# A change to a kernel

A Trainium2 kernel in Tile for eight cores. Each change is traced through the code before it is run; then its result is given, and at the end why.

## The inputs

From the reference program:

~~~python
D_MODEL = 2048
BATCH = 1
SEQ = 512
DEPTH = 1
HEAD_DIM = 64
ATTN_HEADS = 16
ATTN_KV_HEADS = 4
ATTN_GROUP = ATTN_HEADS // ATTN_KV_HEADS
ATTN_WIDTH = ATTN_HEADS * HEAD_DIM
KV_WIDTH = ATTN_KV_HEADS * HEAD_DIM
WINDOW = 128
BLOCK = 128
RWKV_HEADS = 16
RWKV_HEAD_SIZE = 64
RWKV_WIDTH = RWKV_HEADS * RWKV_HEAD_SIZE
DECAY_RANK = 64
ICLR_RANK = 64
VRES_RANK = 32
GATE_RANK = 160
SHIFT_WIDTH = 3 * RWKV_WIDTH + DECAY_RANK + ICLR_RANK + GATE_RANK
FFN_HIDDEN = -(-8 * D_MODEL // (3 * 256)) * 256
IN_SPLITS = (ATTN_WIDTH, KV_WIDTH, KV_WIDTH, SHIFT_WIDTH, D_MODEL, D_MODEL)
N_IN = sum(IN_SPLITS)
NORM_EPS = 1e-5
LNX_EPS = 64e-5
kernel_name = 'hybrid_swa_sink_alibi_rwkv7_gated_swiglu'
_drawn_inputs = setup_float32
def setup_float32(seed: int = 0) -> dict:
    key = jax.random.key(0)
    ks = jax.random.split(key, 32)
    L, D, C = DEPTH, D_MODEL, RWKV_WIDTH
    def nrm(k, shape, scale):
        return jax.random.normal(k, shape, jnp.float32) * scale
    def uni(k, shape, lo, hi):
        return jax.random.uniform(k, shape, jnp.float32, lo, hi)
    return {
        'x': nrm(ks[0], (BATCH, SEQ, D), 1.0),
        'norm_mix': 1.0 + nrm(ks[1], (L, D), 0.02),
        'norm_ffn': 1.0 + nrm(ks[2], (L, D), 0.02),
        'norm_final': 1.0 + nrm(ks[3], (D,), 0.02),
        'w_in': nrm(ks[4], (L, D, N_IN), D ** -0.5),
        'attn_sinks': nrm(ks[5], (L, ATTN_HEADS), 0.5),
        'tshift_mix': uni(ks[6], (L, SHIFT_WIDTH), 0.0, 1.0),
        'decay_up': nrm(ks[7], (L, DECAY_RANK, C), 0.1 * DECAY_RANK ** -0.5),
        'decay_bias': uni(ks[8], (L, C), -5.0, 1.0),
        'iclr_up': nrm(ks[9], (L, ICLR_RANK, C), 0.1 * ICLR_RANK ** -0.5),
        'iclr_bias': nrm(ks[10], (L, C), 0.1),
        'gate_up': nrm(ks[11], (L, GATE_RANK, C), GATE_RANK ** -0.5),
        'k_k': 0.85 + nrm(ks[12], (L, C), 0.05),
        'k_a': 1.0 + nrm(ks[13], (L, C), 0.05),
        'r_k': nrm(ks[14], (L, RWKV_HEADS, RWKV_HEAD_SIZE), 0.1),
        'lnx_w': 1.0 + nrm(ks[15], (L, C), 0.02),
        'lnx_b': nrm(ks[16], (L, C), 0.02),
        'vres_down': nrm(ks[17], (L - 1, D, VRES_RANK), D ** -0.5),
        'vres_mix': uni(ks[18], (L - 1, VRES_RANK), 0.0, 1.0),
        'vres_up': nrm(ks[19], (L - 1, VRES_RANK, C), VRES_RANK ** -0.5),
        'vres_bias': 1.0 + nrm(ks[20], (L - 1, C), 0.1),
        'w_branch_attn': nrm(ks[21], (L, ATTN_WIDTH, D), ATTN_WIDTH ** -0.5),
        'w_branch_rwkv': nrm(ks[22], (L, C, D), C ** -0.5),
        'w_out': nrm(ks[23], (L, D, D), D ** -0.5),
        'ffn_gate': nrm(ks[24], (L, D, FFN_HIDDEN), D ** -0.5),
        'ffn_up': nrm(ks[25], (L, D, FFN_HIDDEN), D ** -0.5),
        'ffn_down': nrm(ks[26], (L, FFN_HIDDEN, D), FFN_HIDDEN ** -0.5),
    }
def setup_float32(seed=0):
    import zlib
    import numpy as np
    out = dict(_drawn_inputs(seed))
    spreads = {}
    factors = {'norm_mix': 4.288,
     'norm_ffn': 13.488,
     'norm_final': 25.405,
     'attn_sinks': 154.244,
     'decay_up': 22.786,
     'iclr_up': 4.41,
     'iclr_bias': 4.307,
     'k_k': 45.403,
     'k_a': 3.442,
     'lnx_w': 64.0,
     'lnx_b': 64.0}
    for name, (base, spread) in spreads.items():
        noise = np.random.default_rng([zlib.crc32(name.encode()), seed]).standard_normal(out[name].shape)
        drawn = base * np.exp(spread * noise) if base else spread * noise
        out[name] = __import__('jax').numpy.asarray(drawn.astype(out[name].dtype))
    for name, factor in factors.items():
        out[name] = (out[name] * factor).astype(out[name].dtype)
    return out
def setup_inputs():
    return {k: jnp.asarray(v).astype(jnp.bfloat16) for k, v in setup_float32(0).items()}
~~~

## The kernel

This version passes the check below. Parts that the changes do not touch are left out, as marked.

~~~python
from collections import deque
from contextlib import ExitStack
import numpy as np
import concourse.bass as bass
import concourse.tile as tile
from concourse import mybir
AF = mybir.ActivationFunctionType
OP = mybir.AluOpType
AX = mybir.AxisListType
BF = mybir.dt.bfloat16
F32 = mybir.dt.float32
I16 = mybir.dt.int16
I32T = mybir.dt.int32
ALL = ("core_a", "core_b", "hbm")
T = 512
D = 2048
RG = [list(range(8))]
CDEC = float(np.exp(-0.5))
SQD = float(np.sqrt(2048.0))
def input_shard_spec():
    col = (None, None, ALL)
    vec = (None, ALL)
    return {
        "decay_up": col, "iclr_up": col, "gate_up": col,
        "decay_bias": vec, "iclr_bias": vec, "k_k": vec, "k_a": vec,
        "lnx_w": vec, "lnx_b": vec, "r_k": (None, ALL, None),
        "attn_sinks": vec,
        "w_branch_attn": col, "w_branch_rwkv": col, "w_out": col,
        "ffn_gate": col, "ffn_up": col, "ffn_down": (None, ALL, None),
    }
# ... lines 31 to 57 left out
def kernel(tc, ins, outs):
    nc = tc.nc
    V, S, G, PE = nc.vector, nc.scalar, nc.gpsimd, nc.tensor
# ... lines 61 to 66 left out
    fl_d = nc.inline_tensor((np.arange(8) > 0).astype(np.float32)[None, :], name="fld")
    pid = nc.sync.partition_id()
    pidv = nc.vector.partition_id()
    es = ExitStack()
    with es:
        cst = es.enter_context(tc.sbuf_pool(name="cst", bufs=1))
# ... lines 73 to 75 left out
        sbe = e1.enter_context(tc.sbuf_pool(name="sbe", bufs=1))
        sb = e1.enter_context(tc.sbuf_pool(name="sb", bufs=1))
# ... lines 78 to 82 left out
        ET = mybir.EngineType
# ... lines 84 to 86 left out
        def mmps(shape=(128, 512), dt=F32):
            return psm.tile(list(shape), dt, name="mm", tag="mm")
        def rwps(shape=(128, 512), dt=F32):
            return psr.tile(list(shape), dt, name="rw", tag="rw")
        def rsqrt(x, n, iters=2):
            y = tny.tile([128, n], F32, name="rq_y%d" % n)
            t_ = tny.tile([128, n], F32, name="rq_t%d" % n)
            V.tensor_scalar(y[:].bitcast(I32T), x[:].bitcast(I32T), -0.5, 1597463007.0, OP.mult, OP.add)
            for _ in range(iters):
                V.scalar_tensor_tensor(t_[:], y[:], -0.5, y[:], OP.mult, OP.mult)
                V.tensor_tensor(t_[:], t_[:], x[:], OP.mult)
                V.scalar_tensor_tensor(y[:], t_[:], 1.5, y[:], OP.add, OP.mult)
            return y
        def rsqrt1(x):
            y = tny.tile([128, 1], F32, name="rq_y1")
            t_ = tny.tile([128, 1], F32, name="rq_t1")
            xh = tny.tile([128, 1], F32, name="rq_h1")
            V.tensor_scalar(y[:].bitcast(I32T), x[:].bitcast(I32T), -0.5, 1597463007.0, OP.mult, OP.add)
            V.tensor_scalar(xh[:], x[:], -0.5, None, OP.mult)
            for _ in range(2):
                V.scalar_tensor_tensor(t_[:], y[:], xh[:], y[:], OP.mult, OP.mult)
                V.scalar_tensor_tensor(y[:], t_[:], 1.5, y[:], OP.add, OP.mult)
            return y
        win = ins["w_in"][0, :, :].rearrange("(k p) n -> p k n", p=128)
        cb = cst.tile([128, cb_np.shape[1]], BF, name="cb")
        hTq = [pj.tile([128, 8, 8, 66], BF, name="hT%d" % i) for i in range(2)]
        w_gb = pj.tile([128, 16, 256], BF, name="w_gb")
        w_ga = pj.tile([128, 16, 256], BF, name="w_ga")
        w_rkv = pj.tile([128, 3, 16, 128], BF, name="w_rkv")
        w_r, w_k, w_v = (w_rkv[:, j, :, :] for j in range(3))
        w_lr = pj.tile([128, 16, 288], BF, name="w_lr", tag="w_lr")
        nc.scalar.dma_start(out=cb[:, 0:128], in_=cb_d[:, 0:128])
        ngx = sb.tile([32, 128], BF, name="ngx")
        nc.scalar.dma_start(out=ngx[0:16, :], in_=ins["norm_mix"][0, :].rearrange("(k p) -> k p", p=128))
        x64 = sb.tile([128, 1024], BF, name="x64", tag="ya4")
        for h in range(2):
            nc.sync.dma_start(out=x64[64 * h:64 * h + 64, :], in_=ins["x"][0, bass.ds(pid * 64, 64), h * 1024:(h + 1) * 1024])
        prev = nc.sync.snap(((pid + 7) % 8) * 64 + 63)
        nc.sync.dma_start(out=ngx[16:32, :], in_=ins["x"][0, bass.ds(prev, 1), :].rearrange("a (k p) -> (a k) p", p=128))
        flag = sb.tile([128, 1], F32, name="flag")
        nc.sync.dma_start(out=flag[:], in_=fl_d[0, bass.ds(pid, 1)].partition_broadcast(128))
        f32c = cst.tile([128, f32_np.shape[1]], F32, name="f32c")
        nc.sync.dma_start(out=f32c[:, 514:578], in_=f32_d[:, 514:578])
        nc.sync.dma_start(out=w_lr[:], in_=win[:, :, 4608:4896])
        prw = sb.tile([16, 128], BF, name="prw")
        G.memset(prw[:], 0.0)
        ts_ = ins["tshift_mix"]
        nc.sync.dma_start(out=prw[3:5, :], in_=ts_[0, 3072:3328].rearrange("(a b) -> a b", a=2))
        nc.sync.dma_start(out=prw[5:6, 0:32], in_=ts_[0:1, 3328:3360])
        for j in range(3):
            nc.sync.dma_start(out=prw[j:j + 1, :], in_=ts_[0:1, bass.ds(pid * 128 + j * 1024, 128)])
        for j, n in ((6, "decay_bias"), (7, "iclr_bias"), (8, "k_k"), (9, "k_a"), (11, "lnx_w"), (12, "lnx_b")):
            nc.sync.dma_start(out=prw[j:j + 1, :], in_=ins[n][0:1, :])
        nc.sync.dma_start(out=prw[10:11, :], in_=ins["r_k"][0:1, :, :].rearrange("a h n -> a (h n)"))
        nc.sync.dma_start(out=prw[13:15, :], in_=ins["norm_ffn"][0, bass.ds(pid * 256, 256)].rearrange("(m p) -> m p", p=128))
        nc.sync.dma_start(out=w_k, in_=win[:, :, bass.ds(pid * 128 + 2560, 128)])
        dup_up = cst.tile([128, 128], BF, name="dup_up")
        nc.sync.dma_start(out=dup_up[0:64, :], in_=ins["decay_up"][0, :, :])
        nc.sync.dma_start(out=dup_up[64:128, :], in_=ins["iclr_up"][0, :, :])
        gup = cst.tile([128, 2, 128], BF, name="gup")
        nc.sync.dma_start(out=gup[:, 0, :], in_=ins["gate_up"][0, 0:128, :])
        nc.sync.dma_start(out=gup[0:32, 1, :], in_=ins["gate_up"][0, 128:160, :])
        warm = sb.tile([128, T], BF, name="warm")
        V.memset(warm[:], 0.0)
        RS = sb.tile([128, T], F32, name="RS")
        onef = sb.tile([128, 128], F32, name="onef")
        V.memset(onef[:], 1.0)
        hsq = [sbe.tile([128, 8, 66], BF, name="hs%d" % i) for i in range(2)]
        for i in range(2):
            G.memset(hsq[i][:, :, 65:66], 0.0)
        lrs = sb.tile([128, 3, 65], F32, name="lrs")
        G.memset(lrs[:], 0.0)
        mk = cst.tile([128, 6, 128], I16, name="mk")
        slope = cst.tile([128, 2], F32, name="slope")
        sinkb = cst.tile([128, 2], BF, name="sinkb")
        gf = cst.tile([128, 256], BF, name="gf")
        I = cb[:, 0:128]
        BO = cb[:, 128:256]
        CEN = cb[:, 256:384]
        ONES = cb[:, 384:512]
        DUP = cb[:, 512:640]
        LOW0 = cb[:, 640:768]
        LV = [cb[:, 768 + 128 * l:896 + 128 * l] for l in range(7)]
        ALI = f32c[:, 0:256]
        B8 = f32c[:, 256:384]
        I32 = f32c[:, 384:512]
        IND32 = f32c[:, 512:514]
        I64x2 = f32c[:, 514:578]
        wps = mmps()
        for i in range(16):
            PE.matmul(wps[:], lhsT=warm[:, 0:128], rhs=warm[:], start=True, stop=True)
        kact = [(k % 2) * 8 + k // 2 for k in range(16)]
        byk = lambda t_: t_.rearrange("p (h k) -> p k h", h=2)
        gmix = cst.tile([128, 8, 2], F32, name="gmix")
        gflat = gmix[:].rearrange("p k h -> p (k h)")
        ngp = mmps((128, 32), BF)
        PE.transpose(ngp[:], ngx[:], I[0:32, 0:32])
        V.tensor_scalar(gmix[:], byk(ngp[:, 0:16]), SQD, None, OP.mult)
        pf = cst.tile([128, 16], F32, name="pf")
        omm = cst.tile([128, 8], F32, name="omm")
        ss2 = cst.tile([128, 2], F32, name="ss2")
        junk = sb.tile([128, 1024], BF, name="junk", tag="ya_all")
        xpv = sb.tile([128, 8, 2], F32, name="xpv")
        S.activation(xpv[:], byk(ngp[:, 16:32]), AF.Copy, scale=flag[:])
        S.activation(junk[:], x64[:], AF.Square, accum_out=ss2[:, 0:1])
        S.activation(junk[:, 0:16], xpv[:].rearrange("p k h -> p (k h)"), AF.Square, accum_out=ss2[:, 1:2])
        for i in range(2):
            tps = rwps((128, 4, 128), BF)
            for k in range(4):
                PE.transpose(tps[:, k, :], x64[:, (4 * i + k) * 128:(4 * i + k + 1) * 128], I)
            V.tensor_tensor(hsq[i][:, :, 1:65], tps[:].rearrange("p k (h t) -> p (k h) t", h=2),
                            gflat[:, 8 * i:8 * i + 8].unsqueeze(2).broadcast_to([128, 8, 64]), OP.mult)
            V.tensor_tensor(hsq[i][:, :, 0], xpv[:, 4 * i:4 * i + 4, :].rearrange("p k h -> p (k h)"), gflat[:, 8 * i:8 * i + 8], OP.mult)
        def allgather(dst, src, pat="R p f -> S p R f", stream=None):
            with tc.collective(replica_groups=RG, shared_outs=[dst], sems=1, stream=stream) as cc:
                (r,) = cc.sems
                inc = cc.remote_dma_broadcast_einops(dst, src, remote_sem=r, repeat=pat)
                cc.wait_inc(r, inc, acquire=[dst])
        for i in range(2):
            allgather(hTq[i][:].rearrange("p r k t -> p r (k t)"), hsq[i][:].rearrange("p k t -> p (k t)"), stream="s%d" % i)
        ssb = sbe.tile([128, 2, 128], F32, name="ssb")
        V.tensor_copy(ssb[:], ss2[:].unsqueeze(2).broadcast_to([128, 2, 128]))
        ssp = mmps((128, 65))
        PE.matmul(ssp[:, 0:1], lhsT=ssb[:, 1, :], rhs=onef[:, 0:1], start=True, stop=True)
        PE.matmul(ssp[:, 1:65], lhsT=ssb[:, 0, :], rhs=I64x2, start=True, stop=True)
        ssi = tny.tile([128, 65], F32, name="ssi")
        V.tensor_scalar(ssi[:], ssp[:], 2048e-5, None, OP.add)
        rsl = rsqrt(ssi, 65)
        RSr = sbe.tile([1, 8, 64], F32, name="RSr")
        allgather(RSr[:], rsl[0:1, 1:65], stream="f0")
        lrp = mmps((128, 3, 65))
        for m, (c0, n) in enumerate(((0, 128), (128, 128), (256, 32))):
            for k in range(16):
# ... lines 220 to 228 left out
        lrd = sbe.tile([128, 3, 64], F32, name="lrd")
# ... lines 230 to 232 left out
        lra = sbe.tile([128, 3, 64], BF, name="lra")
        S.activation(lra[0:64, 0, :], lrd[0:64, 0, :], AF.Tanh)
        V.tensor_copy(lra[64:128, 0, :], lrd[64:128, 0, :])
        lrt = sbe.tile([128, 2, 64], F32, name="lrt")
        S.activation(lrt[:], lrd[:, 1:3, :], AF.Tanh, scale=0.5)
        V.tensor_scalar(lra[:, 1:3, :], lrt[:], 0.5, 0.5, OP.mult, OP.add)
        lrall = sbe.tile([128, 8, 192], BF, name="lrall")
        allgather(lrall[:], lra[:].rearrange("p a b -> p (a b)"), stream="f1")
        lrv = lrall[:].rearrange("p r (a b) -> p r a b", a=3)
        def hold(t_, *src):
            G.tensor_copy(t_, src[0])
        w_qkv = pj.tile([128, 2, 16, 128], BF, name="w_qkv", tag="w_lr")
        w_q = w_qkv[:, 0, :, :]
        w_kv = w_qkv[:, 1, :, :]
        w_b = sp_.tile([128, 2, 8, 256], BF, name="w_b", tag="w_b")
        w_ba, w_br = w_b[:, 0], w_b[:, 1]
        w_o = sp_.tile([128, 16, 256], BF, name="w_o", tag="w_o")
        xmy = sp_.tile([128, 4, 256], BF, name="xmy")
# ... lines 251 to 267 left out
        nc.sync.dma_start(out=w_br, in_=ins["w_branch_rwkv"][0, :, :].rearrange("(k p) n -> p k n", p=128))
        nc.sync.dma_start(out=xmy[:], in_=ins["x"][0, :, bass.ds(pid * 256, 256)].rearrange("(i p) n -> p i n", p=128))
        nc.sync.dma_start(out=w_o[:], in_=ins["w_out"][0, :, :].rearrange("(k p) n -> p k n", p=128))
        SC = []
        for c in range(4):
            t_ = sb.tile([128, 2, 4, 128], BF, name="SC%d" % c)
            G.memset(t_[:, 0, :, :], 0.0)
            SC.append(t_)
        Lp = sb.tile([128, 4, 130], F32, name="Lp", tag="Lp")
        G.memset(Lp[:, :, 0:1], 0.0)
        G.memset(Lp[:, :, 129:130], 0.0)
        MT = [None]
        St = [None]
        for i in range(2):
            t_ = sb.tile([128, 128], BF, name="MT%d" % i)
            G.memset(t_[:], 0.0)
            MT.append(t_)
        for i in range(3):
            t_ = sb.tile([128, 128], BF, name="St%d" % i)
            G.memset(t_[:], 0.0)
            St.append(t_)
        bias = sb.tile([128, 2, 256], F32, name="bias")
        for h in range(2):
            G.tensor_scalar(bias[:, h, :], ALI, slope[:, h:h + 1], None, OP.mult)
        X, XT = [], []
        for g in range(2):
            X.append(wk.tile([128, 4, 128], BF, name="X%d" % g))
            XT.append(wk.tile([128, 4, 128], BF, name="XT%d" % g))
            for t_ in (X[g], XT[g]):
                G.tensor_copy(t_[:], I.unsqueeze(1).broadcast_to([128, 4, 128]))
        rsps = mmps()
        PE.matmul(rsps[:], lhsT=onef[0:1, :], rhs=RSr[:].rearrange("p r t -> p (r t)"), start=True, stop=True)
        S.copy(RS[:], rsps[:])
        RSt = RS[:]
        def hrhs(k):
            return hTq[k // 8][:, :, k % 8, 1:65]
        def proj(w, c0, n=128):
            ps = mmps()
            for k in range(16):
                PE.matmul(ps[0:n, :], lhsT=w[:, kact[k], c0:c0 + n], rhs=hrhs(k), start=(k == 0), stop=(k == 15))
            return ps
        pend = deque()
        def later(n, lhs, rhs, post):
            hold_ = {}
            def one(k):
                if k == 0:
                    hold_["ps"] = mmps()
                PE.matmul(hold_["ps"][:], lhsT=lhs(k), rhs=rhs(k), start=(k == 0), stop=(k == n - 1))
                if k == n - 1:
                    post(hold_["ps"])
            for k in range(n):
                pend.append(lambda k=k: one(k))
        def fill(n):
            for _ in range(n):
                if pend:
                    pend.popleft()()
        def later_proj(w, c0, post):
            later(16, lambda k: w[:, kact[k], c0:c0 + 128], hrhs, post)
        q_sb = sb.tile([128, T], BF, name="q_sb")
        kv_sb = sb.tile([128, T], BF, name="kv_sb")
        k2 = sb.tile([128, T], BF, name="k2")
        vat = sb.tile([128, 4, 64], BF, name="vat")
        ta = sb.tile([128, 2, T], BF, name="ta")
        tb = sb.tile([128, 2, T], BF, name="tb")
        later_proj(w_q, 0, lambda ps: V.scalar_tensor_tensor(q_sb[:], ps[:], 0.125, RSt, OP.mult, OP.mult))
        def kv_post(ps):
            V.tensor_tensor(kv_sb[:], ps[:], RSt, OP.mult)
        later_proj(w_kv, 0, kv_post)
        def gate_post(t_, m):
            def post(ps):
                pr = wk.tile([128, T + 2], F32, name="pr", tag="pr")
                V.tensor_tensor(pr[:, 0:T], ps[:], RSt, OP.mult)
                S.activation(t_[:, m, :], pr[:, 0:T], AF.Tanh, scale=0.5)
            return post
        for t_, w in ((ta, w_ga), (tb, w_gb)):
            for m in range(2):
                later_proj(w, m * 128, gate_post(t_, m))
        f0 = sb.tile([128, 4], F32, name="f0")
        def shift(ps, j, name):
            o = (sb if name == "v_s" else sbe).tile([128, T], BF, name=name)
            pr = wk.tile([128, T + 2], F32, name="pr", tag="pr")
            V.memset(pr[:, 0:2], 0.0)
            V.tensor_tensor(pr[:, 2:514], ps[:], RSt, OP.mult)
            t_ = wk.tile([128, T], F32, name="sht", tag="sht")
            S.activation(t_[:], pr[:, 2:514], AF.Copy, scale=omm[:, j:j + 1])
            V.scalar_tensor_tensor(o[:], pr[:, 1:513], pf[:, j:j + 1], t_[:], OP.mult, OP.add)
            G.tensor_copy(f0[:, j:j + 1], t_[:, 0:1])
            return o
        k_s = shift(proj(w_k, 0), 1, "k_s")
        sq = sbe.tile([128, T], BF, name="sq")
        S.activation(sq[:], k_s[:], AF.Square, scale=pf[:, 8:9])
        r_s = shift(proj(w_r, 0), 0, "r_s")
        n8 = rwps((128, 8))
        for c in range(4):
            PE.matmul(n8[:, 2 * c:2 * c + 2], lhsT=sq[:, c * 128:(c + 1) * 128], rhs=BO[:, 0:128:64], start=True, stop=True)
        nx = tny.tile([128, 8], F32, name="nx")
        V.tensor_scalar(nx[:], n8[:], 1e-24, None, OP.max)
        rn8 = rsqrt(nx, 8)
        rnb = sbe.tile([128, 4, 128], BF, name="rnb")
        V.tensor_copy(rnb[:].rearrange("p c (h d) -> p (c h) d", h=2), rn8[:].unsqueeze(2).broadcast_to([128, 8, 64]))
        zp = rwps()
        PE.matmul(zp[:], lhsT=dup_up[0:64, :], rhs=lrv[0:64, :, 0, :], start=True, stop=True)
        sig = sb.tile([128, T], F32, name="sig", tag="sig")
        S.activation(sig[:], zp[:], AF.Tanh, bias=omm[:, 4:5], scale=0.5)
        V.tensor_scalar(sig[:], sig[:], 0.5, 0.5, OP.mult, OP.add)
        ap_ = rwps()
        PE.matmul(ap_[:], lhsT=dup_up[64:128, :], rhs=lrv[64:128, :, 0, :], start=True, stop=True)
        a_s = sbe.tile([128, T], BF, name="a_s")
        S.activation(a_s[:], ap_[:], AF.Tanh, bias=omm[:, 5:6], scale=0.5)
        S.activation(f0[:, 3:4], ap_[:, 0:1], AF.Tanh, bias=omm[:, 5:6], scale=0.5)
        for c in range(4):
            V.tensor_tensor_scan(Lp[:, c, 1:129], ONES, sig[:, c * 128:(c + 1) * 128], 0.0, OP.mult, OP.add)
        Lc = sbe.tile([128, 4, 130], F32, name="Lc", tag="Lc")
        V.tensor_tensor(Lc[:], Lp[:], Lp[:, :, 64:65].broadcast_to([128, 4, 130]), OP.subtract)
        Ep = sbe.tile([128, 4, 130], BF, name="Ep")
        En = sbe.tile([128, 4, 130], BF, name="En")
        S.activation(Ep[:], Lc[:], AF.Exp, scale=-CDEC)
        S.activation(En[:], Lc[:], AF.Exp, scale=CDEC)
        V.tensor_scalar(a_s[:], a_s[:], 0.5, 0.5, OP.mult, OP.add)
        km = sbe.tile([128, T], BF, name="km")
        V.tensor_scalar(km[:], a_s[:], pf[:, 9:10], omm[:, 3:4], OP.mult, OP.add)
        V.tensor_tensor(km[:], km[:], k_s[:], OP.mult)
        G.tensor_scalar(f0[:, 3:4], f0[:, 3:4], 0.5, 0.5, OP.mult, OP.add)
        G.tensor_scalar(f0[:, 3:4], f0[:, 3:4], pf[:, 9:10], omm[:, 3:4], OP.mult, OP.add)
        G.tensor_tensor(f0[:, 3:4], f0[:, 3:4], f0[:, 1:2], OP.mult)
        G.tensor_tensor(f0[:, 3:4], f0[:, 3:4], f0[:, 0:1], OP.mult)
        v4 = lambda t_: t_[:].rearrange("p (c t) -> p c t", c=4)
        AR = sbe.tile([128, 4, 2, 128], BF, name="AR")
        V.tensor_tensor(AR[:, :, 1, :], v4(r_s), Ep[:, :, 1:129], OP.mult)
        kt = sbe.tile([128, 4, 128], BF, name="kt")
        V.tensor_tensor(kt[:], v4(km), En[:, :, 1:129], OP.mult)
        vps = proj(w_v, 0)
        nn = rwps()
        for c in range(4):
            PE.matmul(nn[:, c * 128:(c + 1) * 128], lhsT=rnb[:, c, :], rhs=I, start=True, stop=True)
        kkn = sbe.tile([128, T], BF, name="kkn")
        V.scalar_tensor_tensor(kkn[:], k_s[:], pf[:, 8:9], nn[:], OP.mult, OP.mult)
        V.scalar_tensor_tensor(AR[:, :, 0, :], v4(kkn), -1.0, Ep[:, :, 0:128], OP.mult, OP.mult)
        be = sbe.tile([128, T], BF, name="be")
        V.tensor_tensor(be[:], kkn[:], a_s[:], OP.mult)
        bt = sbe.tile([128, 4, 128], BF, name="bt")
        V.tensor_tensor(bt[:], v4(be), En[:, :, 1:129], OP.mult)
        gam = sb.tile([128, 4], F32, name="gam")
        V.tensor_tensor(gam[:, 0:3], Lc[:, 0:3, 128], Lp[:, 1:4, 64], OP.add)
        S.activation(gam[:, 0:3], gam[:, 0:3], AF.Exp, scale=-CDEC)
        gp = rwps()
        PE.matmul(gp[:], lhsT=gup[:, 0, :], rhs=lrv[:, :, 1, :], start=True, stop=False)
        PE.matmul(gp[:], lhsT=gup[0:32, 1, :], rhs=lrv[0:32, :, 2, :], start=False, stop=True)
        g_s = sb.tile([128, T], BF, name="g_s")
        S.copy(g_s[:], gp[:])
        fill(24)
        v_s = shift(vps, 2, "v_s")
        rk = sb.tile([128, T], BF, name="rk")
        def tokmaj(src3, name, eng):
            tp = rwps((128, 4, 128), BF)
            for c in range(4):
                PE.transpose(tp[:, c, :], src3[:, c, :], I)
            o = sb.tile([128, 4, 128], BF, name=name)
            eng(o[:], tp[:])
            return o
        sinkf = sb.tile([128, 2], F32, name="sinkf")
        V.tensor_copy(sinkf[:], sinkb[:])
        ya = sb.tile([128, T], BF, name="ya")
        ya_all = sb.tile([128, 8, T], BF, name="ya_all", tag="ya_all")
        Pms = {}
        def attn_kv():
            kd = mmps()
            PE.matmul(kd[:], lhsT=DUP[0:64, :], rhs=kv_sb[0:64, :], start=True, stop=True)
            S.copy(k2[:], kd[:])
            vtp = mmps((128, 4, 64), BF)
            for b in range(4):
                PE.transpose(vtp[:, b, :], kv_sb[64:128, b * 128:(b + 1) * 128], I[64:128, 64:128])
            S.copy(vat[:], vtp[:])
        def attn_scores(b):
            lo = 0 if b else 128
            sc = wk.tile([128, 2, 256], F32, name="sc")
            for h in range(2):
                hp = slice(64 * h, 64 * h + 64)
                ps = mmps((128, 256))
                PE.matmul(ps[:, lo:256], lhsT=q_sb[hp, b * 128:(b + 1) * 128],
                          rhs=k2[hp, (b - 1) * 128 + lo:(b + 1) * 128], start=True, stop=True)
                V.tensor_tensor(sc[:, h, lo:256], ps[:, lo:256], bias[:, h, lo:256], OP.add)
            mx = tny.tile([128, 2], F32, name="mx")
            V.tensor_reduce(mx[:], sc[:, :, lo:256], AX.X, OP.max)
            V.tensor_tensor(mx[:], mx[:], sinkf[:], OP.max)
            nmx = tny.tile([128, 2], F32, name="nmx")
            V.tensor_scalar(nmx[:], mx[:], -1.0, None, OP.mult)
            den = tny.tile([128, 2], F32, name="den")
            Pm = wk.tile([128, 2, 256], BF, name="Pm")
            for h in range(2):
                S.activation(Pm[:, h, lo:256], sc[:, h, lo:256], AF.Exp, bias=nmx[:, h:h + 1], accum_out=den[:, h:h + 1])
            es_ = tny.tile([128, 2], F32, name="es_")
# ... lines 460 to 466 left out
        def attn_pv(b):
# ... lines 468 to 473 left out
            PT = wk.tile([128, 2, 2, 128], BF, name="PT")
# ... lines 475 to 477 left out
            for h in range(2):
# ... lines 479 to 481 left out
                PE.matmul(op_[hp, :], lhsT=vat[:, b, :], rhs=PT[:, h, 1, :], start=(b == 0), stop=True)
            S.copy(ya[:, b * 128:(b + 1) * 128], op_[:])
        ms.close()
        for c in range(4):
            for h in range(2):
                hp = slice(64 * h, 64 * h + 64)
                ps = rwps((128, 4, 128))
                PE.matmul(ps[:, 0:2, :], lhsT=bt[hp, c, :], rhs=AR[hp, c, :, :], start=True, stop=True)
                PE.matmul(ps[:, 2:4, :], lhsT=kt[hp, c, :], rhs=AR[hp, c, :, :], start=True, stop=True)
                if h == 0:
                    V.copy_predicated(SC[c][:, h, :, :], mk[:, 0:4, :], ps[:])
                else:
                    o = SC[c][:, h, :, :]
                    S.copy(o, ps[:])
                    G.affine_select(o[:, 0:3:2, :], o[:, 0:3:2, :], pattern=[[0, 2], [1, 128]], base=0,
                                    channel_multiplier=-1, compare_op=OP.is_gt, fill=0.0)
                    G.affine_select(o[:, 1:4:2, :], o[:, 1:4:2, :], pattern=[[0, 2], [1, 128]], base=0,
                                    channel_multiplier=-1, compare_op=OP.is_ge, fill=0.0)
                fill(1)
        s0 = rwps((1, 2))
        PE.matmul(s0[:], lhsT=f0[:, 3:4], rhs=IND32, start=True, stop=True)
        V.tensor_copy(SC[0][0:1, :, 3, 0], s0[:])
        b4_ = lambda m: m.unsqueeze(1).broadcast_to([128, 4, 128])
        for g in range(2):
            ps = [rwps((128, 2, 128)) for _ in range(2)]
            for h in range(2):
                hp = slice(64 * h, 64 * h + 64)
                for j in range(2):
                    PE.matmul(ps[h][:, j, :], lhsT=AR[hp, 2 * g + j, 0, :], rhs=bt[hp, 2 * g + j, :], start=True, stop=True)
                V.copy_predicated(X[g][:, h:4:2, :], mk[:, 4:5, :].broadcast_to([128, 2, 128]), ps[h][:])
            for j in range(2):
                V.copy_predicated(XT[g][:, 2 * j:2 * j + 2, :], mk[:, 5:6, :].broadcast_to([128, 2, 128]), SC[2 * g + j][:, :, 0, :])
            fill(2)
        NO = {}
        for l in range(1, 7):
            for g in range(2):
                t_ = wk.tile([128, 4, 128], BF, name="NO%d" % g, bufs=3)
                for j in range(2):
                    G.tensor_tensor(t_[:, 2 * j:2 * j + 2, :], SC[2 * g + j][:, :, 0, :], LV[l].unsqueeze(1).broadcast_to([128, 2, 128]), OP.mult)
                NO[l, g] = t_
        btok = tokmaj(bt[:], "btok", S.copy)
        ktok = tokmaj(kt[:], "ktok", S.copy)
        vtok = tokmaj(v4(v_s), "vtok", S.copy)
        AQ = [sb.tile([128, 4, 128], BF, name="AQ%d" % g) for g in range(2)]
        tp = rwps((128, 4, 128), BF)
        for c in range(4):
            PE.transpose(tp[:, c, :], AR[:, c, 0, :], I)
        for g in range(2):
            S.copy(AQ[g][:, :, 0:64], tp[:, 2 * g:2 * g + 2, :].rearrange("p c (h d) -> p (c h) d", h=2))
        for g in range(2):
            ps = rwps((128, 4, 64))
            for j in range(4):
                c, h = 2 * g + j // 2, j % 2
                PE.matmul(ps[:, j, :], lhsT=SC[c][:, h, 2, :], rhs=vtok[:, c, 64 * h:64 * h + 64], start=True, stop=True)
            S.copy(AQ[g][:, :, 64:128], ps[:])
        fill(2)
        attn_kv()
        for l in range(1, 7):
            T1 = []
            for g in range(2):
                ps = rwps((128, 4, 128))
                for j in range(4):
                    PE.matmul(ps[:, j, :], lhsT=NO[l, g][:, j, :], rhs=X[g][:, j, :], start=True, stop=True)
                t_ = wk.tile([128, 4, 128], BF, name="T1%d" % g)
                V.tensor_tensor(t_[:], ps[:], b4_(I), OP.add)
                T1.append(t_)
            fill(3)
            if l == 1:
                V.scalar_tensor_tensor(rk[:], r_s[:], pf[:, 10:11], km[:], OP.mult, OP.mult)
                bps = rwps()
                PE.matmul(bps[:], lhsT=BO, rhs=rk[:], start=True, stop=True)
                bv = sb.tile([128, T], F32, name="bv", tag="sig")
                V.tensor_tensor(bv[:], bps[:], v_s[:], OP.mult)
                V.tensor_scalar(bv[:], bv[:], pf[:, 12:13], None, OP.add)
            if l >= 2 and l < 6:
                attn_scores(l - 2)
            for g in range(2):
                XTn = wk.tile([128, 4, 128], BF, name="XT%d" % g)
                Xn = wk.tile([128, 4, 128], BF, name="X%d" % g)
# ... lines 561 to 574 left out
        PQ = []
        for g in range(2):
# ... lines 577 to 579 left out
            t_ = sb.tile([128, 4, 128], BF, name="PQ%d" % g)
# ... lines 581 to 584 left out
        Gs = sb.tile([128, 3, 64], F32, name="Gs")
# ... lines 586 to 609 left out
        Wt = sb.tile([128, 3, 128], BF, name="Wt")
# ... lines 611 to 619 left out
        yr = sb.tile([128, T], BF, name="yr")
        st = tny.tile([128, 8, 6], F32, name="gn_st")
        mv = tny.tile([128, 8, 2], F32, name="gn_mv")
# ... lines 623 to 636 left out
        ve = tny.tile([128, 8], F32, name="gn_v")
        V.tensor_scalar(ve[:], mv[:, :, 1], 64e-5, None, OP.add)
        yrs = rsqrt(ve, 8)
        nmr = tny.tile([128, 8], F32, name="gn_n")
        V.scalar_tensor_tensor(nmr[:], mv[:, :, 0], -1.0, yrs[:], OP.mult, OP.mult)
        fill(1000)
        xT = sp_.tile([128, 2, T], F32, name="xT")
# ... lines 644 to 648 left out
        ma = sb.tile([128, 2, T], F32, name="ma", tag="ya4")
# ... lines 650 to 654 left out
        for g in range(2):
            yn = wk.tile([128, 4, 64], BF, name="yn")
# ... lines 657 to 666 left out
        for g in range(2):
            cs = slice(g * 256, (g + 1) * 256)
            yb = wk.tile([128, 256], F32, name="yb")
# ... lines 670 to 676 left out
        w_u345 = fw.tile([128, 16, 640], BF, name="w_u345")
        yr_all = [fw.tile([128, 8, 256], BF, name="yr_all%d" % g) for g in range(2)]
        w_u01 = fw.tile([128, 16, 512], BF, name="w_u01")
        w_u2 = fw.tile([128, 16, 256], BF, name="w_u2")
# ... lines 681 to 691 left out
        for g in range(2):
            t_ = sp_.tile([128, 2, 256], BF, name="mg%d" % g)
            gs = slice(g * 256, (g + 1) * 256)
            for m in range(2):
# ... lines 696 to 698 left out
                mb = wk.tile([128, 256], F32, name="mb", tag="sht")
# ... lines 700 to 703 left out
        sb = es.enter_context(tc.sbuf_pool(name="sb2", bufs=1, reuse_waits="tile"))
        wk = es.enter_context(tc.sbuf_pool(name="wk2", bufs=2, reuse_waits="tile"))
        mg_all = []
        for g in range(2):
            t_ = sb.tile([128, 8, 512], BF, name="mg_all%d" % g)
# ... lines 709 to 714 left out
        def wout_mm(g, m, ps, k0, k1):
            for k in range(k0, k1):
                PE.matmul(ps[:], lhsT=w_o[:, k, m * 128:(m + 1) * 128], rhs=mg_all[g][:, k, :], start=(k == 0), stop=(k == 15))
        def wout_post(g, m, ps):
            V.scalar_tensor_tensor(x2s[g][:, m, :], ps[:], 0.5, xT[:, m, g * 256:(g + 1) * 256], OP.mult, OP.add)
            V.tensor_scalar(xgs[g][:, m, :], x2s[g][:, m, :], pf[:, 13 + m:14 + m], None, OP.mult)
            S.activation(x2sq[g][:, m, :], x2s[g][:, m, :], AF.Square)
        def xg_gather(g):
# ... lines 723 to 725 left out
            ssr = sb.tile([1, 256], F32, name="ssr%d" % g)
            S.copy(ssr[:], sp[:])
            xga = sb.tile([128, 8, 512], BF, name="xg_all%d" % g)
            ss_all = sb.tile([8, 256], F32, name="ss_all%d" % g)
# ... lines 730 to 736 left out
        def residual(i):
            tp = rwps((128, 256))
            for m in range(2):
                PE.transpose(tp[:, m * 128:(m + 1) * 128], x2s[i // 2][:, m, (i % 2) * 128:(i % 2 + 1) * 128], I32)
            x2tok = sb.tile([128, 256], F32, name="x2tok%d" % i)
            S.copy(x2tok[:], tp[:])
            x2toks.append(x2tok)
        xgs, x2sq = [], []
        for g in range(2):
            x2s.append(sb.tile([128, 2, 256], F32, name="x2_%d" % g))
            xgs.append(sb.tile([128, 2, 256], BF, name="xg_%d" % g))
            x2sq.append(sb.tile([128, 2, 256], BF, name="x2sq%d" % g))
# ... lines 749 to 765 left out
        def ffn_scales(g):
            s4 = rwps((128, 2))
            for i in range(2):
                PE.matmul(s4[:, i:i + 1], lhsT=s4sb[g][:, i * 128:(i + 1) * 128], rhs=IND32[0:8, 0:1], start=True, stop=True)
            s4s = tny.tile([128, 2], F32, name="s4s")
            V.tensor_scalar(s4s[:], s4[:], 2048e-5, None, OP.add)
            rs4 = rsqrt(s4s, 2)
            rs4b = sb.tile([128, 2, 128], F32, name="rs4b%d" % g)
            V.tensor_copy(rs4b[:], rs4[:].unsqueeze(2).broadcast_to([128, 2, 128]))
            return rs4b
        def ffn_scales2(g, rs4b):
            sp = rwps((128, 256))
            for i in range(2):
                PE.matmul(sp[:, i * 128:(i + 1) * 128], lhsT=rs4b[:, i, :], rhs=I32, start=True, stop=True)
            rsu = sb.tile([128, 256], F32, name="rsu%d" % g)
            rsg = sb.tile([128, 256], F32, name="rsg%d" % g)
            V.tensor_scalar(rsg[:], sp[:], SQD * 0.5, None, OP.mult)
            V.tensor_scalar(rsu[:], sp[:], SQD, None, OP.mult)
            return rsg, rsu
        G.tensor_copy(w_u345[0:1, 0, 0:640:320], xg_all[0][0:1, 0, 0:2])
# ... lines 786 to 789 left out
        wd = sb.tile([128, 6, D], BF, name="wd")
        G.memset(wd[64:128, 5, :], 0.0)
        G.tensor_copy(wd[0:1, :, 0:1], xg_all[1][0:1, 0:6, 0:1])
        for j in range(5):
            nc.sync.dma_start(out=wd[:, j, :], in_=ins["ffn_down"][0, j * 128:(j + 1) * 128, :])
        nc.sync.dma_start(out=wd[0:64, 5, :], in_=ins["ffn_down"][0, 640:704, :])
        for t_i in range(16):
            nc.sync.dma_start(out=gf[t_i * 8:(t_i + 1) * 8, :], in_=ins["norm_final"][:].rearrange("(c f) -> c f", c=8))
        def glu(hid, sc_, pg, pu, gp_, up_, n, j):
            rsg, rsu = sc_
            g2 = wk.tile([128, 256], F32, name="g2", tag="g2")
            th = wk.tile([128, 256], F32, name="th", tag="th")
            u2 = wk.tile([128, 256], F32, name="u2", tag="u2")
            V.tensor_tensor(g2[0:n, :], pg[gp_, :], rsg[gp_, :], OP.mult)
            S.activation(th[0:n, :], g2[0:n, :], AF.Tanh)
            V.tensor_tensor(u2[0:n, :], pu[up_, :], rsu[up_, :], OP.mult)
            V.scalar_tensor_tensor(g2[0:n, :], th[0:n, :], 1.0, g2[0:n, :], OP.add, OP.mult)
            V.tensor_tensor(hid[0:n, j, :], g2[0:n, :], u2[0:n, :], OP.mult)
        fos = {}
        def down(hid, i, mid=None):
            snd = wk.tile([128, D], BF, name="snd", tag="snd")
            il = i % 2
            for n in range(4):
                if n == 3 and mid:
                    mid()
                ps = mmps()
                for j in range(6):
                    PE.matmul(ps[:], lhsT=hid[:, j, il * 128:(il + 1) * 128], rhs=wd[:, j, n * 512:(n + 1) * 512],
# ... lines 818 to 824 left out
            rcv = wk.tile([128, 8, 256], BF, name="rcv", tag="rcv")
# ... lines 826 to 829 left out
        def final_a(i, rcv):
            ps = rwps((128, 256))
            for r in range(8):
                PE.matmul(ps[:], lhsT=I, rhs=rcv[:, r, :], start=(r == 0), stop=(r == 7))
            fj = wk.tile([128, 256], F32, name="fj", tag="u2")
            fs = wk.tile([128, 1], F32, name="fs", tag="fs")
            S.activation(fj[:], ps[:], AF.Square, accum_out=fs[:])
            fos[i] = (ps, fs)
        def final_b(i):
            ps, fs = fos.pop(i)
            ps2 = rwps((128, 1))
            PE.matmul(ps2[:], lhsT=B8, rhs=fs[:], start=True, stop=True)
            fr = wk.tile([128, 1], F32, name="fr", tag="fr")
            V.tensor_scalar(fr[:], ps2[:], 1.0 / 2048, 1e-5, OP.mult, OP.add)
            fr = rsqrt1(fr)
            fo = wk.tile([128, 256], BF, name="fo", tag="fo")
            V.scalar_tensor_tensor(fo[:], ps[:], fr[:], gf[:], OP.mult, OP.mult)
            fa = wk.tile([128, 8, 256], BF, name="fa", tag="fa")
            allgather(fa[:], fo[:], stream="f%d" % (i % 2))
            nc.sync.dma_start(out=outs[0][0, i * 128:(i + 1) * 128, :].rearrange("(r t) (c f) -> (t c) r f", r=8, c=8), in_=fa[:])
        rcvs = []
        for g in range(2):
            xgv = xg_all[g][:].rearrange("p r (m t) -> p (r m) t", m=2)
            hid = sb.tile([128, 6, 256], BF, name="hid%d" % g)
            G.memset(hid[64:128, 5, :], 0.0)
            def gumm(wc):
                ps = mmps((128, 256))
                for k in range(16):
                    PE.matmul(ps[:], lhsT=wc[0][:, k, wc[1]:wc[1] + 128], rhs=xgv[:, k, :], start=(k == 0), stop=(k == 15))
                return ps
# ... lines 860 to 879 left out
~~~

## The check

Each version is built for the chip and then run in the instruction-level simulator with its race detector on. The run must end, and the outputs must be finite and agree with the reference within bounds. A version can fail by a data race, a semaphore race, a deadlock, NaN or inf, wrong values, a read of memory that it has not written, or a refusal by the build. The simulator fills memory that was never written with NaN and refuses most reads of bytes that still belong to an earlier tile. Tile gives a tile its slot at its first write; tiles of one tag take their slots in the order in which the code first writes them, while other ready work may be reordered; a deadlock over slots is found when the kernel is built.

## Change 1, to the kernel above

~~~diff
--- before.py
+++ after.py
@@ -116,36 +116,37 @@
         w_r, w_k, w_v = (w_rkv[:, j, :, :] for j in range(3))
         w_lr = pj.tile([128, 16, 288], BF, name="w_lr", tag="w_lr")
         nc.scalar.dma_start(out=cb[:, 0:128], in_=cb_d[:, 0:128])
-        ngx = sb.tile([32, 128], BF, name="ngx")
-        nc.scalar.dma_start(out=ngx[0:16, :], in_=ins["norm_mix"][0, :].rearrange("(k p) -> k p", p=128))
+        ngr = sb.tile([16, 128], BF, name="ngr")
+        nc.scalar.dma_start(out=ngr[:], in_=ins["norm_mix"][0, :].rearrange("(k p) -> k p", p=128))
         x64 = sb.tile([128, 1024], BF, name="x64", tag="ya4")
         for h in range(2):
             nc.sync.dma_start(out=x64[64 * h:64 * h + 64, :], in_=ins["x"][0, bass.ds(pid * 64, 64), h * 1024:(h + 1) * 1024])
+        nc.sync.dma_start(out=w_lr[:], in_=win[:, :, 4608:4896])
+        nc.sync.dma_start(out=w_k, in_=win[:, :, bass.ds(pid * 128 + 2560, 128)])
         prev = nc.sync.snap(((pid + 7) % 8) * 64 + 63)
-        nc.sync.dma_start(out=ngx[16:32, :], in_=ins["x"][0, bass.ds(prev, 1), :].rearrange("a (k p) -> (a k) p", p=128))
-        flag = sb.tile([128, 1], F32, name="flag")
-        nc.sync.dma_start(out=flag[:], in_=fl_d[0, bass.ds(pid, 1)].partition_broadcast(128))
-        f32c = cst.tile([128, f32_np.shape[1]], F32, name="f32c")
-        nc.sync.dma_start(out=f32c[:, 514:578], in_=f32_d[:, 514:578])
-        nc.sync.dma_start(out=w_lr[:], in_=win[:, :, 4608:4896])
+        xpr = sb.tile([16, 128], BF, name="xpr")
         prw = sb.tile([16, 128], BF, name="prw")
         G.memset(prw[:], 0.0)
         ts_ = ins["tshift_mix"]
-        nc.sync.dma_start(out=prw[3:5, :], in_=ts_[0, 3072:3328].rearrange("(a b) -> a b", a=2))
-        nc.sync.dma_start(out=prw[5:6, 0:32], in_=ts_[0:1, 3328:3360])
+        f32c = cst.tile([128, f32_np.shape[1]], F32, name="f32c")
+        nc.scalar.dma_start(out=f32c[:, 514:578], in_=f32_d[:, 514:578])
+        nc.scalar.dma_start(out=prw[3:5, :], in_=ts_[0, 3072:3328].rearrange("(a b) -> a b", a=2))
+        nc.scalar.dma_start(out=prw[5:6, 0:32], in_=ts_[0:1, 3328:3360])
+        for j, n in ((6, "decay_bias"), (7, "iclr_bias"), (8, "k_k"), (9, "k_a"), (11, "lnx_w"), (12, "lnx_b")):
+            nc.scalar.dma_start(out=prw[j:j + 1, :], in_=ins[n][0:1, :])
+        nc.scalar.dma_start(out=prw[10:11, :], in_=ins["r_k"][0:1, :, :].rearrange("a h n -> a (h n)"))
+        nc.sync.dma_start(out=xpr[:], in_=ins["x"][0, bass.ds(prev, 1), :].rearrange("a (k p) -> (a k) p", p=128))
+        flag = sb.tile([128, 1], F32, name="flag")
+        nc.sync.dma_start(out=flag[:], in_=fl_d[0, bass.ds(pid, 1)].partition_broadcast(128))
         for j in range(3):
             nc.sync.dma_start(out=prw[j:j + 1, :], in_=ts_[0:1, bass.ds(pid * 128 + j * 1024, 128)])
-        for j, n in ((6, "decay_bias"), (7, "iclr_bias"), (8, "k_k"), (9, "k_a"), (11, "lnx_w"), (12, "lnx_b")):
-            nc.sync.dma_start(out=prw[j:j + 1, :], in_=ins[n][0:1, :])
-        nc.sync.dma_start(out=prw[10:11, :], in_=ins["r_k"][0:1, :, :].rearrange("a h n -> a (h n)"))
         nc.sync.dma_start(out=prw[13:15, :], in_=ins["norm_ffn"][0, bass.ds(pid * 256, 256)].rearrange("(m p) -> m p", p=128))
-        nc.sync.dma_start(out=w_k, in_=win[:, :, bass.ds(pid * 128 + 2560, 128)])
         dup_up = cst.tile([128, 128], BF, name="dup_up")
-        nc.sync.dma_start(out=dup_up[0:64, :], in_=ins["decay_up"][0, :, :])
-        nc.sync.dma_start(out=dup_up[64:128, :], in_=ins["iclr_up"][0, :, :])
         gup = cst.tile([128, 2, 128], BF, name="gup")
-        nc.sync.dma_start(out=gup[:, 0, :], in_=ins["gate_up"][0, 0:128, :])
-        nc.sync.dma_start(out=gup[0:32, 1, :], in_=ins["gate_up"][0, 128:160, :])
+        G.dma_start(out=dup_up[0:64, :], in_=ins["decay_up"][0, :, :])
+        G.dma_start(out=dup_up[64:128, :], in_=ins["iclr_up"][0, :, :])
+        G.dma_start(out=gup[:, 0, :], in_=ins["gate_up"][0, 0:128, :])
+        G.dma_start(out=gup[0:32, 1, :], in_=ins["gate_up"][0, 128:160, :])
         warm = sb.tile([128, T], BF, name="warm")
         V.memset(warm[:], 0.0)
         RS = sb.tile([128, T], F32, name="RS")
@@ -172,28 +173,32 @@
         I32 = f32c[:, 384:512]
         IND32 = f32c[:, 512:514]
         I64x2 = f32c[:, 514:578]
+        S.activation(warm[0:1, 0:1], warm[0:1, 1:2], AF.Tanh)
         wps = mmps()
-        for i in range(16):
-            PE.matmul(wps[:], lhsT=warm[:, 0:128], rhs=warm[:], start=True, stop=True)
+        for i in range(9):
+            PE.matmul(wps[:, 0:384], lhsT=warm[:, 128:256], rhs=warm[:, 128:512], start=True, stop=True)
         kact = [(k % 2) * 8 + k // 2 for k in range(16)]
         byk = lambda t_: t_.rearrange("p (h k) -> p k h", h=2)
         gmix = cst.tile([128, 8, 2], F32, name="gmix")
         gflat = gmix[:].rearrange("p k h -> p (k h)")
-        ngp = mmps((128, 32), BF)
-        PE.transpose(ngp[:], ngx[:], I[0:32, 0:32])
-        V.tensor_scalar(gmix[:], byk(ngp[:, 0:16]), SQD, None, OP.mult)
+        ngp = mmps((128, 16), BF)
+        PE.transpose(ngp[:], ngr[:], I[0:16, 0:16])
+        V.tensor_scalar(gmix[:], byk(ngp[:]), SQD, None, OP.mult)
         pf = cst.tile([128, 16], F32, name="pf")
         omm = cst.tile([128, 8], F32, name="omm")
         ss2 = cst.tile([128, 2], F32, name="ss2")
         junk = sb.tile([128, 1024], BF, name="junk", tag="ya_all")
         xpv = sb.tile([128, 8, 2], F32, name="xpv")
-        S.activation(xpv[:], byk(ngp[:, 16:32]), AF.Copy, scale=flag[:])
         S.activation(junk[:], x64[:], AF.Square, accum_out=ss2[:, 0:1])
-        S.activation(junk[:, 0:16], xpv[:].rearrange("p k h -> p (k h)"), AF.Square, accum_out=ss2[:, 1:2])
         for i in range(2):
             tps = rwps((128, 4, 128), BF)
             for k in range(4):
                 PE.transpose(tps[:, k, :], x64[:, (4 * i + k) * 128:(4 * i + k + 1) * 128], I)
+            if i == 0:
+                xpp = mmps((128, 16), BF)
+                PE.transpose(xpp[:], xpr[:], I[0:16, 0:16])
+                S.activation(xpv[:], byk(xpp[:]), AF.Copy, scale=flag[:])
+                S.activation(junk[:, 0:16], xpv[:].rearrange("p k h -> p (k h)"), AF.Square, accum_out=ss2[:, 1:2])
             V.tensor_tensor(hsq[i][:, :, 1:65], tps[:].rearrange("p k (h t) -> p (k h) t", h=2),
                             gflat[:, 8 * i:8 * i + 8].unsqueeze(2).broadcast_to([128, 8, 64]), OP.mult)
             V.tensor_tensor(hsq[i][:, :, 0], xpv[:, 4 * i:4 * i + 4, :].rearrange("p k h -> p (k h)"), gflat[:, 8 * i:8 * i + 8], OP.mult)
@@ -286,18 +291,12 @@
             t_ = sb.tile([128, 128], BF, name="St%d" % i)
             G.memset(t_[:], 0.0)
             St.append(t_)
-        bias = sb.tile([128, 2, 256], F32, name="bias")
-        for h in range(2):
-            G.tensor_scalar(bias[:, h, :], ALI, slope[:, h:h + 1], None, OP.mult)
         X, XT = [], []
         for g in range(2):
             X.append(wk.tile([128, 4, 128], BF, name="X%d" % g))
             XT.append(wk.tile([128, 4, 128], BF, name="XT%d" % g))
             for t_ in (X[g], XT[g]):
                 G.tensor_copy(t_[:], I.unsqueeze(1).broadcast_to([128, 4, 128]))
-        rsps = mmps()
-        PE.matmul(rsps[:], lhsT=onef[0:1, :], rhs=RSr[:].rearrange("p r t -> p (r t)"), start=True, stop=True)
-        S.copy(RS[:], rsps[:])
         RSt = RS[:]
         def hrhs(k):
             return hTq[k // 8][:, :, k % 8, 1:65]
@@ -353,10 +352,13 @@
             V.scalar_tensor_tensor(o[:], pr[:, 1:513], pf[:, j:j + 1], t_[:], OP.mult, OP.add)
             G.tensor_copy(f0[:, j:j + 1], t_[:, 0:1])
             return o
-        k_s = shift(proj(w_k, 0), 1, "k_s")
+        kps = proj(w_k, 0)
+        rsps = mmps()
+        PE.matmul(rsps[:], lhsT=onef[0:1, :], rhs=RSr[:].rearrange("p r t -> p (r t)"), start=True, stop=True)
+        S.copy(RS[:], rsps[:])
+        k_s = shift(kps, 1, "k_s")
         sq = sbe.tile([128, T], BF, name="sq")
         S.activation(sq[:], k_s[:], AF.Square, scale=pf[:, 8:9])
-        r_s = shift(proj(w_r, 0), 0, "r_s")
         n8 = rwps((128, 8))
         for c in range(4):
             PE.matmul(n8[:, 2 * c:2 * c + 2], lhsT=sq[:, c * 128:(c + 1) * 128], rhs=BO[:, 0:128:64], start=True, stop=True)
@@ -377,6 +379,7 @@
         S.activation(f0[:, 3:4], ap_[:, 0:1], AF.Tanh, bias=omm[:, 5:6], scale=0.5)
         for c in range(4):
             V.tensor_tensor_scan(Lp[:, c, 1:129], ONES, sig[:, c * 128:(c + 1) * 128], 0.0, OP.mult, OP.add)
+        rps = proj(w_r, 0)
         Lc = sbe.tile([128, 4, 130], F32, name="Lc", tag="Lc")
         V.tensor_tensor(Lc[:], Lp[:], Lp[:, :, 64:65].broadcast_to([128, 4, 130]), OP.subtract)
         Ep = sbe.tile([128, 4, 130], BF, name="Ep")
@@ -387,6 +390,12 @@
         km = sbe.tile([128, T], BF, name="km")
         V.tensor_scalar(km[:], a_s[:], pf[:, 9:10], omm[:, 3:4], OP.mult, OP.add)
         V.tensor_tensor(km[:], km[:], k_s[:], OP.mult)
+        nn = rwps()
+        for c in range(4):
+            PE.matmul(nn[:, c * 128:(c + 1) * 128], lhsT=rnb[:, c, :], rhs=I, start=True, stop=True)
+        kkn = sbe.tile([128, T], BF, name="kkn")
+        V.scalar_tensor_tensor(kkn[:], k_s[:], pf[:, 8:9], nn[:], OP.mult, OP.mult)
+        r_s = shift(rps, 0, "r_s")
         G.tensor_scalar(f0[:, 3:4], f0[:, 3:4], 0.5, 0.5, OP.mult, OP.add)
         G.tensor_scalar(f0[:, 3:4], f0[:, 3:4], pf[:, 9:10], omm[:, 3:4], OP.mult, OP.add)
         G.tensor_tensor(f0[:, 3:4], f0[:, 3:4], f0[:, 1:2], OP.mult)
@@ -397,11 +406,6 @@
         kt = sbe.tile([128, 4, 128], BF, name="kt")
         V.tensor_tensor(kt[:], v4(km), En[:, :, 1:129], OP.mult)
         vps = proj(w_v, 0)
-        nn = rwps()
-        for c in range(4):
-            PE.matmul(nn[:, c * 128:(c + 1) * 128], lhsT=rnb[:, c, :], rhs=I, start=True, stop=True)
-        kkn = sbe.tile([128, T], BF, name="kkn")
-        V.scalar_tensor_tensor(kkn[:], k_s[:], pf[:, 8:9], nn[:], OP.mult, OP.mult)
         V.scalar_tensor_tensor(AR[:, :, 0, :], v4(kkn), -1.0, Ep[:, :, 0:128], OP.mult, OP.mult)
         be = sbe.tile([128, T], BF, name="be")
         V.tensor_tensor(be[:], kkn[:], a_s[:], OP.mult)
@@ -415,7 +419,7 @@
         PE.matmul(gp[:], lhsT=gup[0:32, 1, :], rhs=lrv[0:32, :, 2, :], start=False, stop=True)
         g_s = sb.tile([128, T], BF, name="g_s")
         S.copy(g_s[:], gp[:])
-        fill(24)
+        fill(12)
         v_s = shift(vps, 2, "v_s")
         rk = sb.tile([128, T], BF, name="rk")
         def tokmaj(src3, name, eng):
@@ -425,6 +429,9 @@
             o = sb.tile([128, 4, 128], BF, name=name)
             eng(o[:], tp[:])
             return o
+        bias = sb.tile([128, 2, 256], F32, name="bias")
+        for h in range(2):
+            G.tensor_scalar(bias[:, h, :], ALI, slope[:, h:h + 1], None, OP.mult)
         sinkf = sb.tile([128, 2], F32, name="sinkf")
         V.tensor_copy(sinkf[:], sinkb[:])
         ya = sb.tile([128, T], BF, name="ya")
@@ -497,7 +504,7 @@
                                     channel_multiplier=-1, compare_op=OP.is_gt, fill=0.0)
                     G.affine_select(o[:, 1:4:2, :], o[:, 1:4:2, :], pattern=[[0, 2], [1, 128]], base=0,
                                     channel_multiplier=-1, compare_op=OP.is_ge, fill=0.0)
-                fill(1)
+                    fill(2)
         s0 = rwps((1, 2))
         PE.matmul(s0[:], lhsT=f0[:, 3:4], rhs=IND32, start=True, stop=True)
         V.tensor_copy(SC[0][0:1, :, 3, 0], s0[:])
@@ -793,8 +800,7 @@
         for j in range(5):
             nc.sync.dma_start(out=wd[:, j, :], in_=ins["ffn_down"][0, j * 128:(j + 1) * 128, :])
         nc.sync.dma_start(out=wd[0:64, 5, :], in_=ins["ffn_down"][0, 640:704, :])
-        for t_i in range(16):
-            nc.sync.dma_start(out=gf[t_i * 8:(t_i + 1) * 8, :], in_=ins["norm_final"][:].rearrange("(c f) -> c f", c=8))
+        nc.sync.dma_start(out=gf[:], in_=ins["norm_final"][:].rearrange("(c f) -> c f", c=8).unsqueeze(0).broadcast_to([16, 8, 256]))
         def glu(hid, sc_, pg, pu, gp_, up_, n, j):
             rsg, rsu = sc_
             g2 = wk.tile([128, 256], F32, name="g2", tag="g2")
~~~

### Trace

1. The hunks, in order.
   - Loads: `ngx` [32,128] splits into `ngr` [16,128] and `xpr` [16,128]. `w_lr` and `w_k` load earlier. Several `prw` rows and `f32c` columns 514:578 move to the scalar queue, and `dup_up` and `gup` to the GpSimd queue.
   - Warm-up: a Tanh on `warm[0:1, 0:1]` is added. Nine matmuls write `wps[:, 0:384]` instead of 16 over 512 columns.
   - Norm gains: `ngp` becomes [128,16]. A new `mm` tile `xpp` carries the previous row. The `xpv` writes move inside `if i == 0`.
   - `bias` and `rsps`/`RS` are removed from their old places. `RS` is now made after `kps = proj(w_k, 0)`.
   - `proj(w_r, 0)` becomes `rps`, issued after the scans. `r_s = shift(rps, ...)` comes later, and `nn`/`kkn` earlier.
   - `fill(24)` becomes `fill(12)`. `bias` is placed after `tokmaj`.
   - In the score loop, `fill(1)` becomes `fill(2)` at deeper indentation.
   - `gf`: 16 DMAs become one with a broadcast source.

2. Loads: does each new name have a writer before its first read? `ngr[:]` is filled by the scalar DMA before `PE.transpose(ngp[:], ngr[:], I[0:16, 0:16])`. `xpr[:]` is filled by `nc.sync.dma_start(out=xpr[:], ...)` before `PE.transpose(xpp[:], xpr[:], I[0:16, 0:16])`. Each transpose takes 16 partitions to [128,16] in BF, and both operands start at partition 0. `G.memset(prw[:], 0.0)` still precedes every `prw` DMA in the code, and Tile orders the overlapping writes across queues. Rows 0-2, 3-4, 5, 6-9, 10, 11-12 and 13-14 are all still loaded. The `G.dma_start` copies are plain, same-dtype copies, which the GpSimd queue may issue.

3. Warm-up: `warm` is memset whole, so the Tanh reads written bytes. It writes column 0, while the matmuls read 128:256 as weights and 128:512 as the moving operand. The output is 384 fp32, 1536 bytes, within one 2 KiB bank. `wps` columns 384:512 are not written, and no printed line reads them.

4. `xpv`: its first reader among the `tensor_tensor` lines is `hsq[i][:, :, 0]` at i=0, after the `if` body. The second Square writes `ss2[:, 1:2]`, and `ssb` copies `ss2` after the loop. `flag` is loaded earlier. `ss2` is therefore complete when it is read.

5. `RS`: is it read before its new write? `shift` reads `RSt` in `V.tensor_tensor(pr[:, 2:514], ps[:], RSt, OP.mult)`. The first `shift` is `k_s = shift(kps, 1, "k_s")`, which follows `S.copy(RS[:], rsps[:])`. The queued posts run only inside `fill`, later still. `kps` and `rsps` are two `mm` tiles live at once, and `rsps` is freed by a copy that does not depend on `kps`. The passing code also keeps `vps` live while `fill(24)` opens further `mm` tiles, so at least two such tiles coexist there.

6. `r_s` and `f0`: `shift(rps, 0, "r_s")` writes `f0[:, 0:1]` before `G.tensor_tensor(f0[:, 3:4], f0[:, 3:4], f0[:, 0:1], OP.mult)`, and `r_s` itself is written before `AR[:, :, 1, :]`. `kkn` needs `k_s`, `pf` and `nn`; `nn` needs `rnb`, made above it. `kkn` has one PSUM tensor input, `nn`, which the Trainium skill's PSUM page allows for VectorE. `rps` is drained before `vps = proj(w_v, 0)` is read, and neither waits on the other's reader.

7. `bias`: the only printed reader is `attn_scores`, first called at l=2 of the level loop, after the new place. `ALI` and `slope` do not depend on the move.

8. The fill counts need a hand run, because `pend` is drained only by `fill`. The queue is built in this order: `later_proj(w_q, 0, ...)` gives items 1-16, `later_proj(w_kv, 0, kv_post)` gives items 17-32, then four gate projections give 64 more. `kv_post` writes `kv_sb` only when `k == n - 1`, which is item 32. Does item 32 still run before `attn_kv()`?

   Before the change: 24, then `fill(1)` for each of 4 x 2 (c, h) trips = 8, making 32. Then `fill(2)` for g=0 and g=1 makes 36, and `fill(2)` before `attn_kv()` makes 38. Item 32 has run.

   After the change: `fill(12)` leaves 12. The new `fill(2)` stands at the indentation of `G.affine_select`, so it is inside the `else` and runs only for h=1. c=0 gives 14, c=1 gives 16 (the last q item, so `q_sb` is written), c=2 gives 18, c=3 gives 20. The X loop adds 2 at g=0 (22) and 2 at g=1 (24). The `fill(2)` just before `attn_kv()` gives 26.

9. Is there another `fill` between? From `fill(12)` to `attn_kv()` the only omitted lines lie inside the bodies of `attn_scores` and `attn_pv`, neither of which is called before then. `tokmaj`, the `NO` loop and the `AQ` loops contain no `fill`. So the count at `attn_kv()` is 26, with kv items 17-26 issued (k=0 to 9) and items 27-32 still queued.

10. At that point `attn_kv` issues `PE.matmul(kd[:], lhsT=DUP[0:64, :], rhs=kv_sb[0:64, :], ...)` and transposes of `kv_sb[64:128, ...]`. The only printed writer of `kv_sb` is `kv_post`. It is issued six items later, by the `fill(3)` calls at l=1 (29) and l=2 (32). Could Tile hold the read back for that later write? Dependencies follow the traced order, so the later write is ordered after the read, not before. `kv_sb` therefore has no earlier writer, on any schedule. `k2` and `vat` would be built from bytes never written, or the read meets a tile with no slot yet.

11. Scores: `q_sb` was finished at item 16, so only the key/value side is affected. The open `hold_["ps"]` of the kv projection also stays live across `kd` and `vtp`. Whether three `mm` slots are needed depends on the pool's size, which is in left-out lines. That stays open and is not needed for the finding.

12. `gf`: the source is [16, 8, 256] with a zero step outermost, and the destination `gf[:]` is [128, 256]. Each has 32768 elements, and row 8t+c receives chunk c, as before. A repeated source is legal on the DMA page of the Trainium skill, and each destination element is named once. Whether the builder accepts a 3-D source against a 2-D destination of equal size is not shown by any printed line; it leaves a small chance of a refusal.

13. Weighing: step 10 is certain on every schedule and lies early in the kernel. The `gf` shapes are only a possible refusal at the build, and the slot question is only possible too. The forecast is a read of `kv_sb` before anything writes it.

Verdict before the run: it reads memory that it has not written, or goes out of bounds (chance of passing: 4 in 100).

### Result

The version read memory that it had not written, or went out of bounds.

~~~text
concourse.bass_interp.WorkerFailure: Worker process crashed during simulation: 1 (exit code 1), 2 (exit code 1), 3 (exit code 1), 4 (exit code 1), 5 (exit code 1), 7 (exit code 1), 8 (exit code 1)
Worker 1 raised RuntimeError: Attempt to read data for sbuf tensor kv_sb_383 (id: 65) accessed memory that's uninitialized
(The other workers' errors are in this exception's `raised`, and on stderr.)
~~~

## Trying a fix

Steps 8 to 10 found this fault: worker 1's message names kv_sb_383, the kv_sb tile whose only printed writer is kv_post, item 32, against 26 items issued at attn_kv(). A repair can issue six more items first; the fill directly before the call leaves the earlier, lighter fills as changed.

~~~diff
--- before.py
+++ after.py
@@ -542,5 +542,5 @@
                 PE.matmul(ps[:, j, :], lhsT=SC[c][:, h, 2, :], rhs=vtok[:, c, 64 * h:64 * h + 64], start=True, stop=True)
             S.copy(AQ[g][:, :, 64:128], ps[:])
-        fill(2)
+        fill(8)
         attn_kv()
         for l in range(1, 7):
~~~

The count becomes 12 + 8 + 4 + 8 = 32, so kv_post writes all of kv_sb before attn_kv() reads it, and the kv projection's mm tile is closed before kd and vtp open. The gate items start later, but fill(1000) still drains them; a left-out earlier reader of ta or tb is unlikely. The message comes from the simulation, so the build most likely accepted the gf shapes. A later fault that the first hid remains the main risk. Chance of passing: 88 in 100.

The patched version passed the check.

The run confirms that issuing item 32 before `attn_kv()` is enough; the patched version was not run on a chip. The patch cures the fault at one place; it gives back six of the twelve items by which the change had lightened the filling before `attn_kv()`. The forecast's "The gate items start later" holds against the starting kernel; against the failing version they start earlier, at l=1. By the same count, `fill(12)` is another place to mend, as `fill(18)`; that was not run.

## Why change 1 failed

Tile derives dependencies from the traced order, so a read traced before the only write of its tile cannot be held for it. Before the change, 38 drained items protected these lines, six more than needed.

A chip's result would be spoiled: the matmul and transposes would take whatever bytes the slot held, and `k2` and `vat` would feed the scores and the output with no error. On the chip: not run.

The trace in hindsight. The forecast was right, and steps 8 to 10 decided it. Step 10's totals of 29 and 32 count only the printed `fill` calls: lines 561 to 574, inside the level loop, are left out. The finding does not need those totals. The result settles the doubt of step 12: the build accepted the `gf` source, since the simulation ran. The patched version leaves the `gf` line alone and passes, so `gf` is no fault. The failing version also reached the simulation, so step 11's slot question brought no deadlock at the build. With item 32 run, no projection's tile is open across `kd` and `vtp`, so the pass of the patched version says nothing of that question. Step 11 also missed that the starting kernel, at 38 items, already holds the first gate projection's tile open across both. Step 11 rested on left-out pool lines and said so; step 9 relied on the bodies of `attn_scores` and `attn_pv` not being called before `attn_kv()`, and no printed line before it calls either.

To carry over. When a change alters the counts or the indentation of calls that drain a queue of deferred work, add up the drained items before each consumer and compare the sum with the index of the item that writes what it reads.
